# A change to a kernel

A Trainium2 kernel in Tile. Each change is traced through the code before it is run; then its result is given, and at the end why.

## The inputs

From the reference program:

~~~python
D_MODEL = 1024
BATCH = 1
SEQ = 512
DEPTH = 1
SSD_INNER = 2 * D_MODEL
SSD_HEAD_DIM = 64
SSD_HEADS = SSD_INNER // SSD_HEAD_DIM
SSD_GROUPS = 8
SSD_HEADS_PER_GROUP = SSD_HEADS // SSD_GROUPS
SSD_STATE = 128
SSD_CONV = 4
SSD_CHUNK = 128
SSD_CONV_DIM = SSD_INNER + 2 * SSD_GROUPS * SSD_STATE
SC_WIDTH = D_MODEL
SC_KERNEL = 3
N_EXPERTS = 64
TOP_K = 8
N_EXPERT_GROUPS = 8
TOPK_EXPERT_GROUPS = 4
D_EXPERT = 256
ROUTED_SCALE = 2.5
MOE_BLOCK = 128
LN_EPS = 1e-5
RMS_EPS = 1e-5
ALPHA = (2.0 * DEPTH) ** 0.25
BETA = (8.0 * DEPTH) ** -0.25
_IN_SIZES = (SSD_INNER, SSD_CONV_DIM, SSD_HEADS, SC_WIDTH, SC_WIDTH, SC_WIDTH, D_MODEL, D_MODEL)
IN_COLS = int(sum(_IN_SIZES))
IN_SPLITS = [int(v) for v in np.cumsum(_IN_SIZES)[:-1]]
kernel_name = "hybrid_ssd_shortconv_moe_block"
~~~

The reference program's inputs, by name, type and shape:

~~~text
x: float32 [1, 512, 1024]
c: float32 [1, 1024]
w_ada: float32 [1, 1024, 6144]
b_ada: float32 [1, 6144]
w_in: float32 [1, 1024, 11296]
ssd_conv_w: float32 [1, 4, 4096]
ssd_conv_b: float32 [1, 4096]
ssd_dt_bias: float32 [1, 32]
ssd_A_log: float32 [1, 32]
ssd_D: float32 [1, 32]
ssd_norm_w: float32 [1, 2048]
w_ssd_out: float32 [1, 2048, 1024]
sc_conv_w: float32 [1, 3, 1024]
w_sc_out: float32 [1, 1024, 1024]
w_o: float32 [1, 1024, 1024]
ln1_g: float32 [1, 1024]
ln1_b: float32 [1, 1024]
router_w: float32 [1, 1024, 64]
router_bias: float32 [1, 64]
w_gate: float32 [1, 64, 1024, 256]
w_up: float32 [1, 64, 1024, 256]
w_down: float32 [1, 64, 256, 1024]
sh_gate: float32 [1, 1024, 256]
sh_up: float32 [1, 1024, 256]
sh_down: float32 [1, 256, 1024]
ln2_g: float32 [1, 1024]
ln2_b: float32 [1, 1024]
~~~

## The kernel

This version passes the check below. Parts that the changes do not touch are left out, as marked.

~~~python
from contextlib import ExitStack
import concourse.bass as bass
import concourse.tile as tile
from concourse import mybir
from concourse._compat import with_exitstack
F32 = mybir.dt.float32
FR = mybir.dt.float32r
BF = mybir.dt.bfloat16
I32 = mybir.dt.int32
AF = mybir.ActivationFunctionType
OP = mybir.AluOpType
AX = mybir.AxisListType
PSUM = bass.MemoryType.PSUM
DRAM = bass.MemoryType.DRAM
T, D, P = 512, 1024, 128
KD = D // P
NT = T // P
NH, G, NS, HP = 32, 8, 128, 4
E, FE = 64, 256
ALPHA = 2.0 ** 0.25
EPS = 1e-5
NUNIT = 13
C_Z, C_X, C_B, C_C, C_DT = 0, 2048, 4096, 5120, 6144
C_SB, C_SC, C_SH, C_GA, C_GB = 6176, 7200, 8224, 9248, 10272
NCOL = 11296
@with_exitstack
def block_kernel(ctx: ExitStack, tc: tile.TileContext, a, out, dbg=None):
    nc = tc.nc
    dbg = dbg or {}
    V, S, PE, GP, SY = nc.vector, nc.scalar, nc.tensor, nc.gpsimd, nc.sync
    def dump(name, ap):
        if name in dbg:
            SY.dma_start(dbg[name], ap)
    const = ctx.enter_context(tc.tile_pool(name="const", bufs=1))
    up = ctx.enter_context(tc.tile_pool(name="units", bufs=NUNIT))
    dram = ctx.enter_context(tc.tile_pool(name="dram", bufs=1, space=DRAM))
    ps = ctx.enter_context(tc.tile_pool(name="ps", bufs=1, space=PSUM))
    def bank(tag, bufs, dt=F32):
        return ps.tile([P, 512], dt, name="ps_" + tag, tag=tag, bufs=bufs)
    def unit(shape, dt=F32):
        t_ = up.tile([P, 2048], dt, name="u", tag="u")
        if len(shape) == 1:
            return t_
        return t_.rearrange("p (a b) -> p a b", a=shape[0])
    def rw(x):
        return x.bitcast(F32)
    jp = const.tile([P, P], F32, name="jp")
    GP.iota(jp, pattern=[[1, P]], base=0, channel_multiplier=-1, allow_small_or_imprecise_dtypes=True)
    ident = const.tile([P, P], F32, name="ident")
    V.tensor_scalar(ident, jp, 0.0, None, op0=OP.is_equal)
    tri = const.tile([P, P], F32, name="tri")
    V.tensor_scalar(tri, jp, 0.0, None, op0=OP.is_ge)
    ones = const.tile([P, P], F32, name="ones")
    V.memset(ones, 1.0)
    ones_g = const.tile([P, P], F32, name="ones_g")
    V.memset(ones_g, 1.0 / 256.0)
    epsc = const.tile([P, 1], F32, name="epsc")
    V.memset(epsc, EPS)
    def transpose(o, i, n=P):
        return PE.transpose(o, i, ident[:n, :n])
    def matmul3(o, lh, ll, rh, rl, start, stop):
        PE.matmul(o, lh, rh, start=start, stop=False)
        PE.matmul(o, lh, rl, start=False, stop=False)
        PE.matmul(o, ll, rh, start=False, stop=stop)
    def rows_bcast(ap, n, parts=P):
        return bass.AP(tensor=ap.tensor, offset=ap.offset, ap=[[0, parts], [1, n]])
    cv = const.tile([P, P], F32, name="cv")
    SY.dma_start(cv[:8, :], a["c"].rearrange("o (k p) -> (o k) p", p=P))
    cps = bank("tr", 2)
    transpose(cps[:, :8], cv[:8, :], 8)
    cs = const.tile([P, KD], F32, name="cs")
    S.activation(cs, cps[:, :8], AF.Silu)
    x_sb = {}
    ada_cm = tc.tile_pool(name="adap", bufs=2)
    ada_p = ada_cm.__enter__()
    early = tc.tile_pool(name="early", bufs=1)
    ep = early.__enter__()
    for t in range(NT):
        if t % 2 == 0:
            xu = unit([2, D])
        x_sb[t] = xu[:, t % 2]
        SY.dma_start(x_sb[t], a["x"][0, t * P:(t + 1) * P, :])
    mod_d = dram.tile([12, 512], F32, name="mod_d")
    def ada(j0, pool, nm):
        acc = bank("pj", 3)
        for k in range(KD):
            w = unit([2048])
            SY.dma_start(w, a["w_ada"][0, k * P:(k + 1) * P, j0 * 512:(j0 + 4) * 512])
            for j in range(4):
                PE.matmul(acc[32 * j:32 * j + 1, :], cs[:, k:k + 1], w[:, j * 512:(j + 1) * 512],
                          start=(k == 0), stop=(k == KD - 1), tile_position=(0, 32 * j))
        res = pool.tile([P, 512], F32, name=nm, tag=nm)
        bada = pool.tile([P, 512], F32, name=nm, tag=nm)
        V.memset(res, 0.0)
        for j in range(4):
            SY.dma_start(bada[32 * j:32 * j + 1, :], a["b_ada"][:, (j0 + j) * 512:(j0 + j + 1) * 512])
            V.tensor_tensor(res[32 * j:32 * j + 1, :], acc[32 * j:32 * j + 1, :],
                            bada[32 * j:32 * j + 1, :], op=OP.add)
        return res
    def ada_rows(j0):
        res = ada(j0, wkp, "wk")
        for j in range(4):
            SY.dma_start(mod_d[j0 + j:j0 + j + 1, :], res[32 * j:32 * j + 1, :])
    m0 = ada(0, ada_p, "ada")
    mcol_ps = bank("tr", 2)
# ... lines 106 to 108 left out
    sh1 = const.tile([P, KD], F32, name="sh1")
    sc1 = const.tile([P, KD], F32, name="sc1")
# ... lines 111 to 113 left out
    def ln_stats(pool, src):
        st = pool.tile([P, 2, 6], F32, name="bst", bufs=2)
        for i in range(2):
            V.bn_stats(st[:, i, :], src[:, i * 512:(i + 1) * 512])
        mv = pool.tile([P, 2], F32, name="mv", bufs=2)
        V.bn_aggr(mv, st)
        rs = pool.tile([P, 1], F32, name="rs", bufs=2)
        S.activation(rs, mv[:, 1:2], AF.Sqrt, bias=epsc, scale=1.0)
        rstd = pool.tile([P, 1], F32, name="rstd", bufs=2)
        V.reciprocal(rstd, rs)
        return mv[:, 0:1], rstd
    hu = [(unit([4, T], FR), unit([4, T], FR)) for _ in range(2)]
    def hh(k):
        return hu[k // 4][0][:, k % 4, :]
    def hl(k):
        return hu[k // 4][1][:, k % 4, :]
    for t in range(NT):
        mu, rstd = ln_stats(ep, x_sb[t])
        V.tensor_scalar(x_sb[t], x_sb[t], mu, rstd, op0=OP.subtract, op1=OP.mult)
    wdt = ep.tile([P, KD, NH], F32, name="wdt")
    with nc.allow_non_contiguous_dma(reason="narrow columns"):
        SY.dma_start(wdt, a["w_in"][0, :, C_DT:C_DT + NH].rearrange("(k p) n -> p k n", p=P))
    dtp = bank("pj", 3)
    for k in range(KD):
        tp = bank("tr", 2)
        for t in range(NT):
            transpose(tp[:, t * P:(t + 1) * P], x_sb[t][:, k * P:(k + 1) * P])
        hr = ep.tile([P, T], F32, name="hr", bufs=4)
        V.tensor_scalar(hr, tp, sc1[:, k:k + 1], sh1[:, k:k + 1], op0=OP.mult, op1=OP.add)
        S.activation(hh(k), hr, AF.Copy)
        V.tensor_tensor(hl(k), hr, rw(hh(k)), op=OP.subtract)
# ... lines 145 to 147 left out
    dtb = ep.tile([P, NH], F32, name="dtb")
    SY.dma_start(dtb, rows_bcast(a["ssd_dt_bias"], NH))
    alog = ep.tile([P, NH], F32, name="alog")
    SY.dma_start(alog, rows_bcast(a["ssd_A_log"], NH))
    aneg = ep.tile([P, NH], F32, name="aneg")
    S.activation(aneg, alog, AF.Exp)
    V.tensor_scalar(aneg, aneg, -1.0, None, op0=OP.mult)
    dts = ep.tile([P, T], F32, name="dts")
# ... lines 156 to 159 left out
    dt = const.tile([P, NT, NH], F32, name="dt")
    V.tensor_reduce(dt, dtt.rearrange("p (t j h) -> p t h j", t=NT, j=4), axis=AX.X, op=OP.add)
    V.tensor_tensor(dt, dt, dtb[:, None, :].to_broadcast([P, NT, NH]), op=OP.add)
    u = ep.tile([P, NT, NH], F32, name="sp_u")
    S.activation(u, dt, AF.Abs)
    S.activation(u, u, AF.Exp, scale=-1.0)
    w1 = ep.tile([P, NT, NH], F32, name="sp_w")
    V.tensor_scalar(w1, u, 1.0, None, op0=OP.add)
    lw = ep.tile([P, NT, NH], F32, name="sp_l")
    S.activation(lw, w1, AF.Ln)
    er = ep.tile([P, NT, NH], F32, name="sp_e")
    V.tensor_scalar(er, w1, 1.0, None, op0=OP.subtract)
    V.tensor_tensor(er, u, er, op=OP.subtract)
    rc = ep.tile([P, NT, NH], F32, name="sp_r")
    V.reciprocal(rc, w1)
    V.tensor_tensor(er, er, rc, op=OP.mult)
    V.tensor_tensor(lw, lw, er, op=OP.add)
    V.scalar_tensor_tensor(dt, dt, 0.0, lw, op0=OP.max, op1=OP.add)
    dA = ep.tile([P, NT, NH], F32, name="dA")
# ... lines 179 to 182 left out
    acs = const.tile([P, NT, NH], F32, name="acs")
    V.tensor_copy(acs, cps2[:, :P].rearrange("p (t h) -> p t h", t=NT))
    cdec = const.tile([P, NT, NH], F32, name="cdec")
    S.activation(cdec, cps2[:, P:2 * P].rearrange("p (t h) -> p t h", t=NT), AF.Exp)
    sdec = const.tile([P, NT, NH], F32, name="sdec")
# ... lines 188 to 191 left out
    acT = ep.tile([P, P], F32, name="acT")
    V.tensor_copy(acT, atp[:, :P])
    acs_d = dram.tile([NT * NH, P], F32, name="acs_d")
# ... lines 195 to 197 left out
    vr = ep.tile([P, 2, P], F32, name="vr")
# ... lines 199 to 205 left out
    cw = const.tile([P, 4, 32], F32, name="cw")
    V.tensor_copy(cw, vps[:, :P].rearrange("p (k t) -> p k t", k=4))
    vec = const.tile([P, 72], F32, name="vec")
# ... lines 209 to 211 left out
    dall = ep.tile([P, NH], F32, name="dall")
    SY.dma_start(dall, rows_bcast(a["ssd_D"], NH))
    dcol = const.tile([P, 16], F32, name="dcol")
# ... lines 215 to 218 left out
    wsp = ctx.enter_context(tc.tile_pool(name="wsp", bufs=3))
    wkp = ctx.enter_context(tc.tile_pool(name="wk", bufs=6))
    work_cm = tc.tile_pool(name="work", bufs=1)
    work = work_cm.__enter__()
    def wk():
        return wkp.tile([P, T], F32, name="wk")
    def load_cols(w, c0, ncol):
        v = unit([2048])[:, :KD * ncol].rearrange("p (k n) -> p k n", k=KD)
        SY.dma_start(v, w[:, c0:c0 + ncol].rearrange("(k p) n -> p k n", p=P))
        return v
    def split(src):
        n = src.shape[1:]
        hi = wsp.tile([P, *n], FR, name="whi", tag="whi")
        lo = wsp.tile([P, *n], FR, name="wlo", tag="wlo")
        S.activation(hi, src, AF.Copy)
        V.tensor_tensor(lo, src, rw(hi), op=OP.subtract)
        return hi, lo
    def proj(src, o, xh, xl):
        hi, lo = split(src)
        for k in range(KD):
            matmul3(o, hi[:, k, :], lo[:, k, :], xh(k), xl(k), k == 0, k == KD - 1)
    class Cols:
        def __init__(self):
            self.r = {}
        def load(self, c0, n):
            v = load_cols(a["w_in"][0], c0, n * P)
            for i in range(n):
                self.r[c0 + i * P] = v[:, :, i * P:(i + 1) * P]
        def proj(self, c0, o):
            proj(self.r.pop(c0), o, hh, hl)
    win = Cols()
    yst, sst = {}, {}
    def ssd_load(g):
# ... lines 252 to 255 left out
        od = work.tile([P, 2, NT - 1, P], F32, name="od")
# ... lines 257 to 263 left out
    def ssd_proj(g):
        d = sst[g]
        for nm, c0, tl in (("x0", C_X + g * 256, 2 * g), ("x1", C_X + g * 256 + P, 2 * g + 1),
# ... lines 267 to 274 left out
            r = work.tile([P, T], F32, name="xbc", bufs=8)
# ... lines 276 to 278 left out
        for i in range(2):
            o = bank("pj", 3)
            win.proj(C_Z + g * 256 + i * P, o)
            r = work.tile([P, T], F32, name="zs", bufs=4)
# ... lines 283 to 285 left out
    def ssd_core(g):
# ... lines 287 to 292 left out
        def front(c):
            cs_ = slice(c * P, (c + 1) * P)
            last = c == NT - 1
            bc = work.tile([P, HP, P], F32, name="bc", bufs=2)
# ... lines 297 to 304 left out
            X = work.tile([P, HP, 64], F32, name="X", bufs=2)
            V.tensor_tensor(X, tp[:, 0:256].rearrange("p (h q) -> p h q", h=HP),
                            dt[:, c, hs, None].to_broadcast([P, HP, 64]), op=OP.mult)
            cbm = work.tile([P, P], F32, name="cbm", bufs=2)
            V.tensor_tensor(cbm, tp[:, 384:512], tri, op=OP.mult)
            Bt = Xd = None
            if not last:
                Bt = work.tile([P, P], F32, name="Bt", bufs=2)
                S.activation(Bt, tp[:, 256:384], AF.Copy)
                Xd = work.tile([P, HP, 64], F32, name="Xd", bufs=2)
                V.tensor_tensor(Xd, X, sdec[:, c, hs, None].to_broadcast([P, HP, 64]), op=OP.mult)
            e = work.tile([P, HP, P], F32, name="esc", bufs=2)
# ... lines 317 to 323 left out
        yt = work.tile([P, 2, NT, P], F32, name="yt", bufs=1)
        def back(c):
# ... lines 326 to 337 left out
            if c < NT - 1:
                PE.matmul(sp_[:, 0:256], Bt, Xd.rearrange("p h q -> p (h q)"), start=True, stop=True)
                Sn = work.tile([P, 256], F32, name="Sst", bufs=2)
# ... lines 341 to 363 left out
        for i in range(2):
            y = wk()
            V.scalar_tensor_tensor(y, x[i], dcol[:, 2 * g + i:2 * g + i + 1], yp[i], op0=OP.mult, op1=OP.add)
            V.tensor_tensor(y[:, P:], y[:, P:], yt[:, i, 1:].rearrange("p c l -> p (c l)"), op=OP.add)
            V.tensor_tensor(y, y, d["z%d" % i], op=OP.mult)
            sq = wk()
            S.activation(sq, y, AF.Square)
            PE.matmul(ssp, ones_g, sq, start=(i == 0), stop=(i == 1))
            gt.append(y)
        rr = wk()
        S.activation(rr, ssp, AF.Sqrt, bias=epsc, scale=1.0)
        V.reciprocal(rr, rr)
        for i in range(2):
            tl = 2 * g + i
            if tl % 4 == 0:
                d0 = (unit([4, T], FR), unit([4, T], FR))
                for q in range(4):
                    yst[tl + q] = (d0[0][:, q, :], d0[1][:, q, :])
            yh, yl = yst[tl]
            V.scalar_tensor_tensor(gt[i], gt[i], nw[:, tl:tl + 1], rr, op0=OP.mult, op1=OP.mult)
            S.activation(yh, gt[i], AF.Copy)
            V.tensor_tensor(yl, gt[i], rw(yh), op=OP.subtract)
        yield
    yau = [unit([4, T]) for _ in range(2)]
    def ya(j):
        return yau[j // 4][:, j % 4, :]
    def ya_part(qt):
        w = a["w_ssd_out"][0, qt * 512:(qt + 1) * 512]
        for j in range(KD):
            if j % 4 == 0:
                v = unit([4, 512])
                SY.dma_start(v, w[:, j * P:j * P + 512].rearrange("(k p) n -> p k n", p=P))
            o = bank("pj", 3)
            hi, lo = split(v[:, :, (j % 4) * P:(j % 4 + 1) * P])
            for k in range(4):
                yh, yl = yst[4 * qt + k]
                matmul3(o, hi[:, k, :], lo[:, k, :], yh, yl, k == 0, k == 3)
            if qt == 0:
                S.activation(ya(j), o, AF.Copy)
            else:
                V.tensor_tensor(ya(j), ya(j), o, op=OP.add)
            yield
    vst = {}
    def sc_conv(j):
        if j % 2 == 0:
            for base in (C_SC, C_SH, C_SB):
                win.load(base + j * P, 2)
        pc = bank("pj", 3)
        win.proj(C_SC + j * P, pc)
        c_sb = wk()
        S.activation(c_sb, pc, AF.Copy)
        yield
        ph = bank("pj", 3)
        win.proj(C_SH + j * P, ph)
        pr = wk()
        V.tensor_tensor(pr, ph, c_sb, op=OP.mult)
        uu = c_sb
        S.activation(uu, pr, AF.Copy, scale=scw[:, 2, j:j + 1])
        for s in (1, 2):
            V.scalar_tensor_tensor(uu[:, s:], pr[:, :T - s], scw[:, 2 - s, j:j + 1], uu[:, s:],
                                   op0=OP.mult, op1=OP.add)
        yield
        pb = bank("pj", 3)
        win.proj(C_SB + j * P, pb)
        V.tensor_tensor(uu, pb, uu, op=OP.mult)
        if j % 4 == 0:
            d0 = (unit([4, T], FR), unit([4, T], FR))
            for q in range(4):
                vst[j + q] = (d0[0][:, q, :], d0[1][:, q, :])
        vh, vl = vst[j]
        S.activation(vh, uu, AF.Copy)
        V.tensor_tensor(vl, uu, rw(vh), op=OP.subtract)
        yield
    def sc_all():
        for j in range(KD):
            yield from sc_conv(j)
    def drain(g):
        for _ in g:
            pass
    def zipper(*its):
        its = list(its)
        while its:
            for it in list(its):
                try:
                    next(it)
                except StopIteration:
                    its.remove(it)
    ssd_load(0)
    drain(ssd_proj(0))
    for g in range(1, G):
        ssd_load(g)
        its = [ssd_proj(g), ssd_core(g - 1)]
        if g % 2 and g > 1:
            its.append(ya_part(g // 2 - 1))
        zipper(*its)
        if g in (2, 4):
# ... lines 460 to 462 left out
    for _ in core:
        next(sc_g)
    work_cm.__exit__(None, None, None)
    late_cm = tc.tile_pool(name="late", bufs=1)
    late = late_cm.__enter__()
    drain(ya_part(3))
    drain(sc_g)
    mu_ = [(late.tile([P, 4, T], FR, name="mh", bufs=2), late.tile([P, 4, T], FR, name="ml", bufs=2))
           for _ in range(2)]
    for j in range(KD):
        if j % 2 == 0:
            win.load(C_GA + j * P, 2)
            win.load(C_GB + j * P, 2)
            v = load_cols(a["w_sc_out"][0], j * P, 256)
        pg = bank("pj", 3)
        win.proj(C_GA + j * P, pg)
        sg = wk()
        S.activation(sg, pg, AF.Sigmoid)
        V.tensor_tensor(ya(j), ya(j), sg, op=OP.mult)
        pg = bank("pj", 3)
        win.proj(C_GB + j * P, pg)
        sg = wk()
        S.activation(sg, pg, AF.Sigmoid)
        po = bank("pj", 3)
        proj(v[:, :, (j % 2) * P:(j % 2 + 1) * P], po, lambda k: vst[k][0], lambda k: vst[k][1])
        V.tensor_tensor(sg, po, sg, op=OP.mult)
        V.tensor_tensor(sg, sg, ya(j), op=OP.add)
        mh, ml = mu_[j // 4][0][:, j % 4, :], mu_[j // 4][1][:, j % 4, :]
        S.activation(mh, sg, AF.Copy)
        V.tensor_tensor(ml, sg, rw(mh), op=OP.subtract)
    if "mg" in dbg:
        for i in range(2):
            SY.dma_start(dbg["mg"][:, 4 * i:4 * i + 4, :], rw(mu_[i][0]))
    xr = [unit([2, D]) for _ in range(2)]
    def xrow(t):
        return xr[t // 2][:, t % 2]
    for t in range(NT):
        SY.dma_start(xrow(t), a["x"][0, t * P:(t + 1) * P, :])
    def bvec(src):
        v = late.tile([P, D], F32, name="bv", bufs=2)
        SY.dma_start(v, src)
        return v
    def mod_row(j):
        s2 = mod_d[j:j + 1, :]
        return bass.AP(tensor=s2.tensor, offset=s2.offset, ap=[[0, P], [1, D]])
    wo = []
    for q in range(4):
        r = unit([2, D])
        SY.dma_start(r, a["w_o"][0, q * 256:(q + 1) * 256, :].rearrange("(k p) n -> p k n", p=P))
        hi, lo = unit([2, D], FR), unit([2, D], FR)
        for i in range(2):
            S.activation(hi[:, i], r[:, i], AF.Copy)
            V.tensor_tensor(lo[:, i], r[:, i], rw(hi[:, i]), op=OP.subtract)
            wo.append((hi[:, i], lo[:, i]))
    g1b = bvec(mod_row(4))
    mixs = {}
    for t in range(NT):
        ts_ = slice(t * P, (t + 1) * P)
        for n in range(2):
            o = bank("pj", 3)
            ns_ = slice(n * 512, (n + 1) * 512)
            for k in range(KD):
                matmul3(o, mu_[k // 4][0][:, k % 4, ts_], mu_[k // 4][1][:, k % 4, ts_],
                        wo[k][0][:, ns_], wo[k][1][:, ns_], k == 0, k == KD - 1)
            tm = wk()
            V.tensor_tensor(tm, o, g1b[:, ns_], op=OP.mult)
            V.scalar_tensor_tensor(xrow(t)[:, ns_], xrow(t)[:, ns_], ALPHA, tm, op0=OP.mult, op1=OP.add)
    late_cm.__exit__(None, None, None)
    moe = ctx.enter_context(tc.tile_pool(name="moe", bufs=1))
    vecs = {}
    for nm, src in (("ln1_g", rows_bcast(a["ln1_g"], D)), ("ln1_b", rows_bcast(a["ln1_b"], D)),
                    ("sc2", mod_row(8)), ("sh2", mod_row(6))):
        if len(vecs) % 2 == 0:
            vu = unit([2, D])
        vecs[nm] = vu[:, len(vecs) % 2]
        SY.dma_start(vecs[nm], src)
    V.tensor_scalar(vecs["sc2"], vecs["sc2"], 1.0, None, op0=OP.add)
    h2_d = dram.tile([T, D], F32, name="h2_d")
    y_d = dram.tile([T * 8, D], F32, name="y_d")
    iota1 = moe.tile([P, P], BF, name="iota1")
    GP.iota(iota1, pattern=[[1, P]], base=1, channel_multiplier=0, allow_small_or_imprecise_dtypes=True)
    iota_e = moe.tile([P, E], F32, name="iota_e")
    GP.iota(iota_e, pattern=[[1, E]], base=0, channel_multiplier=0, allow_small_or_imprecise_dtypes=True)
    pcol = moe.tile([P, 1], F32, name="pcol")
    GP.iota(pcol, pattern=[[0, 1]], base=0, channel_multiplier=1, allow_small_or_imprecise_dtypes=True)
    stri = moe.tile([P, P], BF, name="stri")
    V.tensor_scalar(stri, jp, 0.0, None, op0=OP.is_gt)
    onesb = moe.tile([P, P], BF, name="onesb")
    V.memset(onesb, 1.0)
    identb = moe.tile([P, P], BF, name="identb")
    V.tensor_copy(identb, ident)
    glt = moe.tile([P, 8, 8], F32, name="glt")
    GP.iota(glt, pattern=[[1, 8], [-1, 8]], base=0, channel_multiplier=0, allow_small_or_imprecise_dtypes=True)
    V.tensor_scalar(glt, glt, 0.0, None, op0=OP.is_gt)
    rwt = moe.tile([P, KD, E], F32, name="rwt")
    SY.dma_start(rwt, a["router_w"][0].rearrange("(p k) e -> p k e", k=KD))
    rbias = moe.tile([P, E], F32, name="rbias")
    SY.dma_start(rbias, rows_bcast(a["router_bias"], E))
    selb = moe.tile([P, NT, E], BF, name="selb")
    posm = moe.tile([P, NT, E], F32, name="posm")
    gate = moe.tile([P, NT, E], F32, name="gate")
    krank = moe.tile([P, NT, E], F32, name="krank")
    NOTOK = 8192.0
    pay = moe.tile([P, NT, E, 12], BF, name="pay")
    V.memset(pay, 0.0)
    def fill_pay(dst, t):
        n = dst.shape[1]
        V.tensor_copy(dst[:, :, 0], pcol.to_broadcast([P, n]))
        V.memset(dst[:, :, 1], float(t * P))
        V.memset(dst[:, :, 2], -NOTOK)
        V.tensor_scalar(dst[:, :, 4], pcol.to_broadcast([P, n]), 8.0, None, op0=OP.mult)
        V.memset(dst[:, :, 5], float(t * 8 * P))
        V.memset(dst[:, :, 7], -NOTOK)
    for t in range(NT):
        fill_pay(pay[:, t], t)
    def split3(dst, g, tmp):
        V.tensor_copy(dst[..., 0], g)
        V.tensor_tensor(tmp, g, dst[..., 0], op=OP.subtract)
        V.tensor_copy(dst[..., 1], tmp)
        V.tensor_tensor(dst[..., 2], tmp, dst[..., 1], op=OP.subtract)
    def load_gu(wg, wu):
        us = []
        for q in range(2):
            r = unit([4, 512])
            for i, w in enumerate((wg, wu)):
                SY.dma_start(r[:, :, i * FE:(i + 1) * FE],
                             w.rearrange("(p k) n -> p k n", k=KD)[:, 4 * q:4 * q + 4, :])
            us.append(r)
        return us
    def load_d(wd):
        r = unit([2, D])
        SY.dma_start(r, wd.rearrange("(p k) n -> p k n", k=2))
        return r
    def split_gu(us):
        return [split(us[q // 2][:, 2 * (q % 2):2 * (q % 2) + 2, :]) for q in range(4)]
    def xsplit(src_ap, nm):
        hi = moe.tile([P, KD, P], FR, name="xth", bufs=2)
        lo = moe.tile([P, KD, P], FR, name="xtl", bufs=2)
        sv = src_ap.rearrange("p (d k) -> p k d", k=KD)
        tps = []
        for q in range(2):
            tp = bank("tr", 2)
            for k in range(4):
                transpose(tp[:, k * P:(k + 1) * P], sv[:, 4 * q + k, :])
            tv = tp.rearrange("p (k n) -> p k n", k=4)
            S.activation(hi[:, 4 * q:4 * q + 4, :], tv, AF.Copy)
            V.tensor_tensor(lo[:, 4 * q:4 * q + 4, :], tv, rw(hi[:, 4 * q:4 * q + 4, :]), op=OP.subtract)
            tps.append(tv)
        return hi, lo, tps
    def gateup(xh, xl, wgu):
        o = bank("pj", 3)
        for k in range(KD):
            wh, wl = wgu[k // 2]
            matmul3(o, xh[:, k, :], xl[:, k, :], wh[:, k % 2, :], wl[:, k % 2, :], k == 0, k == KD - 1)
        sg = moe.tile([P, FE], F32, name="sg", bufs=2)
        S.activation(sg, o[:, :FE], AF.Silu)
        act = moe.tile([P, FE], F32, name="act", bufs=2)
        V.tensor_tensor(act, sg, o[:, FE:], op=OP.mult)
        tp = bank("tr", 2)
        av = act.rearrange("p (f j) -> p j f", j=2)
        for j in range(2):
            transpose(tp[:, j * P:(j + 1) * P], av[:, j, :])
        ah = moe.tile([P, 2, P], FR, name="ah", bufs=2)
        al = moe.tile([P, 2, P], FR, name="al", bufs=2)
        tv = tp[:, :256].rearrange("p (j n) -> p j n", j=2)
        S.activation(ah, tv, AF.Copy)
        V.tensor_tensor(al, tv, rw(ah), op=OP.subtract)
        return ah, al
    def down(ah, al, wdn):
        os_ = []
        for n in range(2):
            o = bank("y", 2)
            for j in range(2):
                wh, wl = wdn[j]
                matmul3(o, ah[:, j, :], al[:, j, :], wh[:, n * 512:(n + 1) * 512],
                        wl[:, n * 512:(n + 1) * 512], j == 0, j == 1)
            os_.append(o)
        return os_
    sgu = None
    ras = [unit([2, D]) for _ in range(2)]
    def ra(t):
        return ras[t // 2][:, t % 2]
    shw = load_gu(a["sh_gate"][0], a["sh_up"][0])
    shd = load_d(a["sh_down"][0])
    for t in range(NT):
        r = xrow(t)
        mu, rstd = ln_stats(moe, r)
        V.tensor_scalar(r, r, mu, rstd, op0=OP.subtract, op1=OP.mult)
        GP.tensor_tensor(r, r, vecs["ln1_g"], op=OP.mult)
        V.tensor_tensor(r, r, vecs["ln1_b"], op=OP.add)
        if t == 0:
            dump("x1", r)
        V.tensor_scalar(ra(t), r, ALPHA, None, op0=OP.mult)
        mu, rstd = ln_stats(moe, r)
        V.tensor_scalar(r, r, mu, rstd, op0=OP.subtract, op1=OP.mult)
        V.tensor_tensor(r, r, vecs["sc2"], op=OP.mult)
        GP.tensor_tensor(r, r, vecs["sh2"], op=OP.add)
        SY.dma_start(h2_d[t * P:(t + 1) * P, :], r)
        xh, xl, tps = xsplit(r, t)
        hr = moe.tile([P, KD, P], F32, name="hrt", tag="ys", bufs=2)
        for q in range(2):
            V.tensor_copy(hr[:, 4 * q:4 * q + 4, :], tps[q])
        lp = bank("st", 1)
        for k in range(KD):
            PE.matmul(lp[:, :E], hr[:, k, :], rwt[:, k, :], start=(k == 0), stop=(k == KD - 1))
        sc = moe.tile([P, E], F32, name="r_sc", bufs=2)
        S.activation(sc, lp[:, :E], AF.Sigmoid)
        bi = moe.tile([P, E], F32, name="r_bi", bufs=1)
        V.tensor_tensor(bi, sc, rbias, op=OP.add)
        srt = moe.tile([P, 8, 8], F32, name="r_srt", bufs=1)
        for g in range(8):
            V.max(srt[:, g, :], bi[:, g * 8:(g + 1) * 8])
        gs = moe.tile([P, 8], F32, name="r_gs", bufs=1)
        V.tensor_tensor(gs, srt[:, :, 0], srt[:, :, 1], op=OP.add)
        gt = moe.tile([P, 8, 8], F32, name="r_gt", bufs=1)
        eq = moe.tile([P, 8, 8], F32, name="r_eq", bufs=1)
        a_, b_ = gs[:, None, :].to_broadcast([P, 8, 8]), gs[:, :, None].to_broadcast([P, 8, 8])
        V.tensor_tensor(gt, a_, b_, op=OP.is_gt)
        V.tensor_tensor(eq, a_, b_, op=OP.is_equal)
        V.tensor_tensor(eq, eq, glt, op=OP.mult)
        V.tensor_tensor(gt, gt, eq, op=OP.add)
        rk = moe.tile([P, 8], F32, name="r_rk", bufs=1)
        V.tensor_reduce(rk, gt, axis=AX.X, op=OP.add)
        V.tensor_scalar(rk, rk, 4.0, 2.0, op0=OP.is_lt, op1=OP.mult)
        V.tensor_scalar(rk, rk, 1.0, 1e38, op0=OP.subtract, op1=OP.mult)
        V.tensor_tensor(bi.rearrange("p (g i) -> p g i", g=8), bi.rearrange("p (g i) -> p g i", g=8),
                        rk[:, :, None].to_broadcast([P, 8, 8]), op=OP.min)
        top = moe.tile([P, 8], F32, name="r_top", bufs=1)
        V.max(top, bi)
        V.match_replace(bi, in_to_replace=top, in_values=bi, imm_value=-3e38)
        sel = moe.tile([P, E], F32, name="r_sel", bufs=1)
        V.tensor_scalar(sel, bi, -2e38, None, op0=OP.is_lt)
        V.tensor_copy(selb[:, t], sel)
        sm = moe.tile([P, 1], F32, name="r_sm", bufs=2)
        V.scalar_tensor_tensor(gate[:, t], sc, 1.0, sel, op0=OP.mult, op1=OP.mult, accum_out=sm)
        V.reciprocal(sm, sm)
        V.tensor_scalar(gate[:, t], gate[:, t], sm, 2.5, op0=OP.mult, op1=OP.mult)
        pp = bank("st", 1)
        for t2 in range(t + 1):
            PE.matmul(pp[:, :E], onesb if t2 < t else stri, selb[:, t2], start=(t2 == 0), stop=(t2 == t))
        V.scalar_tensor_tensor(posm[:, t], pp[:, :E], 1.0, sel, op0=OP.add, op1=OP.mult)
        sT = bank("tr", 2, BF)
        PE.transpose(sT[:E, :P], selb[:, t], identb)
        sTs = moe.tile([E, P], BF, name="r_sT", bufs=2)
        V.tensor_copy(sTs, sT[:E, :P])
        pk = bank("st", 1)
        PE.matmul(pk[:, :E], sTs, stri[:E, :E], start=True, stop=True)
        V.tensor_copy(krank[:, t], pk[:, :E])
        V.tensor_copy(pay[:, t, :, 6], krank[:, t])
        tmp = moe.tile([P, E], F32, name="r_tmp", bufs=1)
        split3(pay[:, t, :, 8:11], gate[:, t], tmp)
        ah, al = gateup(xh, xl, split_gu(shw))
        os_ = down(ah, al, [split(shd[:, j]) for j in range(2)])
        for n in range(2):
            ns_ = slice(n * 512, (n + 1) * 512)
            S.activation(r[:, ns_], os_[n], AF.Copy)
    g2u = unit([2, D])
    g2b = g2u[:, 0]
    SY.dma_start(g2b, mod_row(10))
    for t in range(NT):
        r = xrow(t)
        V.tensor_tensor(r, r, g2b, op=OP.mult)
        V.tensor_tensor(ra(t), ra(t), r, op=OP.add)
    cp = bank("st", 1)
    for t in range(NT):
        PE.matmul(cp[:, :E], onesb, selb[:, t], start=(t == 0), stop=(t == NT - 1))
    cnt = moe.tile([P, E], F32, name="cnt")
    V.tensor_copy(cnt, cp[:, :E])
    xtra = moe.tile([P, E], F32, name="xtra")
    V.tensor_scalar(xtra, cnt, 128.0, None, op0=OP.is_gt)
    for c in (256.0, 384.0):
        V.scalar_tensor_tensor(xtra, cnt, c, xtra, op0=OP.is_gt, op1=OP.add)
    xb = moe.tile([P, E], BF, name="xb")
# ... lines 736 to 738 left out
    xTs = moe.tile([E, P], BF, name="r_sT", bufs=2)
    V.tensor_copy(xTs, xT[:E, :P])
    sp0 = bank("st", 1)
    PE.matmul(sp0[:, :E], xTs, stri[:E, :E], start=True, stop=True)
    ostart = moe.tile([P, E], F32, name="ostart")
    V.tensor_copy(ostart, sp0[:, :E])
    oend = moe.tile([P, E], F32, name="oend")
    V.tensor_tensor(oend, ostart, xtra, op=OP.add)
    nov = moe.tile([P, 1], I32, name="nov")
    V.tensor_copy(nov, oend[:, E - 1:E])
    NXG = 2
    xgs = [moe.tile([P, D], F32, name="xg%d" % i) for i in range(NXG)]
    for xg in xgs:
        GP.memset(xg, 0.0)
    nblk = [0]
    def slots(pcols, pays):
        oh = moe.tile([P, NT, P], BF, name="oh", bufs=2)
        ip = bank("st", 1)
        for t in range(NT):
            V.tensor_scalar(oh[:, t], iota1, pcols(t), None, op0=OP.is_equal)
            PE.matmul(ip[:, :12], oh[:, t], pays(t), start=(t == 0), stop=(t == NT - 1))
        red = moe.tile([P, 3], F32, name="red", bufs=3)
        V.tensor_reduce(red, ip[:, :12].rearrange("p (a b) -> p a b", b=4), axis=AX.X, op=OP.add)
        idx = moe.tile([P, 2], I32, name="idx", bufs=3)
        V.tensor_scalar(idx, red[:, 0:2], NOTOK, None, op0=OP.add)
        xg = xgs[nblk[0] % NXG]
        nblk[0] += 1
        GP.indirect_dma_start(out=xg, out_offset=None, in_=h2_d[:, :],
                              in_offset=bass.IndirectOffsetOnAxis(ap=idx[:, 0:1], axis=0),
                              bounds_check=T - 1, oob_is_err=False)
        return xg, idx, red
    def expert(xg, idx, red, us, ud):
        xh, xl, _ = xsplit(xg, None)
        ah, al = gateup(xh, xl, split_gu(us))
        os_ = down(ah, al, [split(ud[:, j]) for j in range(2)])
        ys = moe.tile([P, D], F32, name="ys", tag="ys", bufs=2)
        for n in range(2):
            S.activation(ys[:, n * 512:(n + 1) * 512], os_[n], AF.Copy, scale=red[:, 2:3])
        GP.indirect_dma_start(out=y_d[:, :],
                              out_offset=bass.IndirectOffsetOnAxis(ap=idx[:, 1:2], axis=0),
                              in_=ys, in_offset=None, bounds_check=T * 8 - 1, oob_is_err=False)
    def eload(e):
        return load_gu(a["w_gate"][0, e], a["w_up"][0, e]), load_d(a["w_down"][0, e])
    for e in range(E):
        us, ud = eload(e)
        xg, idx, red = slots(lambda t: posm[:, t, e:e + 1], lambda t: pay[:, t, e, :])
        expert(xg, idx, red, us, ud)
    def overflow(o):
        m = moe.tile([P, E], F32, name="o_m", bufs=1)
        V.tensor_scalar(m, ostart, o, None, op0=OP.is_le)
        V.scalar_tensor_tensor(m, oend, o, m, op0=OP.is_gt, op1=OP.mult)
        scr = moe.tile([P, NT, E], F32, name="o_s", bufs=1)
        acc = moe.tile([P, 2], F32, name="o_a", bufs=1)
        V.scalar_tensor_tensor(scr[:, 0], m, 1.0, iota_e, op0=OP.mult, op1=OP.mult, accum_out=acc[:, 0:1])
        V.scalar_tensor_tensor(scr[:, 0], m, 1.0, ostart, op0=OP.mult, op1=OP.mult, accum_out=acc[:, 1:2])
        ei = moe.tile([P, 1], I32, name="o_e", bufs=1)
        V.tensor_copy(ei, acc[:, 0:1])
        off = moe.tile([P, 1], F32, name="o_o", bufs=1)
        V.tensor_scalar(off, o, acc[:, 1:2], 1.0, op0=OP.subtract, op1=OP.add)
        V.tensor_scalar(off, off, 128.0, None, op0=OP.mult)
        mb_ = m[:, None, :].to_broadcast([P, NT, E])
        v3 = moe.tile([P, 3, NT], F32, name="o_v", bufs=1)
        for i, src in enumerate((posm, krank, gate)):
            V.tensor_tensor(scr, src, mb_, op=OP.mult)
            V.tensor_reduce(v3[:, i], scr, axis=AX.X, op=OP.add)
        V.tensor_scalar(v3[:, 0], v3[:, 0], off, None, op0=OP.subtract)
        po = moe.tile([P, NT, 12], BF, name="o_p", bufs=1)
        V.tensor_copy(po, pay[:, :, 0, :])
        V.tensor_copy(po[:, :, 6], v3[:, 1])
        tmp = moe.tile([P, NT], F32, name="o_t", bufs=1)
        split3(po[:, :, 8:11], v3[:, 2], tmp)
        er = nc.values_load(ei[0:1, 0:1], engines=[mybir.EngineType.SP], min_val=0, max_val=E - 1)
        ds = bass.ds(er, 1)
        us = load_gu(a["w_gate"][0, ds].rearrange("o d f -> (o d) f"),
                     a["w_up"][0, ds].rearrange("o d f -> (o d) f"))
        ud = load_d(a["w_down"][0, ds].rearrange("o d f -> (o d) f"))
        xg, idx, red = slots(lambda t: v3[:, 0, t:t + 1], lambda t: po[:, t, :])
        expert(xg, idx, red, us, ud)
    ocur = moe.tile([P, 1], F32, name="ocur")
    V.memset(ocur, 0.0)
    nv = nc.values_load(nov[0:1, 0:1], min_val=0, max_val=32)
    with tc.For_i(0, nv, 1):
        overflow(ocur)
        V.tensor_scalar(ocur, ocur, 1.0, None, op0=OP.add)
    l2 = [unit([2, D])]
    ln2g, ln2b = l2[0][:, 0], l2[0][:, 1]
    SY.dma_start(ln2g, rows_bcast(a["ln2_g"], D))
    SY.dma_start(ln2b, rows_bcast(a["ln2_b"], D))
    g2u = unit([2, D])
    g2b = g2u[:, 0]
    SY.dma_start(g2b, mod_row(10))
    yv = y_d.rearrange("(t p k) d -> t p k d", t=NT, k=8)
    for t in range(NT):
        s_ = None
        for q in range(4):
            yr = unit([2, D])
            SY.dma_start(yr, yv[t][:, 2 * q:2 * q + 2, :])
            V.tensor_tensor(yr[:, 0], yr[:, 0], yr[:, 1], op=OP.add)
            if s_ is not None:
                V.tensor_tensor(yr[:, 0], yr[:, 0], s_, op=OP.add)
            s_ = yr[:, 0]
        V.tensor_tensor(s_, s_, g2b, op=OP.mult)
        V.tensor_tensor(s_, s_, ra(t), op=OP.add)
        mu, rstd = ln_stats(moe, s_)
        V.tensor_scalar(s_, s_, mu, rstd, op0=OP.subtract, op1=OP.mult)
        V.tensor_tensor(s_, s_, ln2g, op=OP.mult)
        V.tensor_tensor(s_, s_, ln2b, op=OP.add)
        SY.dma_start(out[0, t * P:(t + 1) * P, :], s_)
_INS = ["x", "c", "w_ada", "b_ada", "w_in", "ssd_conv_w", "ssd_conv_b", "ssd_dt_bias", "ssd_A_log", "ssd_D",
        "ssd_norm_w", "w_ssd_out", "sc_conv_w", "w_sc_out", "w_o", "ln1_g", "ln1_b", "router_w",
        "router_bias", "w_gate", "w_up", "w_down", "sh_gate", "sh_up", "sh_down", "ln2_g", "ln2_b"]
def kernel(**inputs):
# ... lines 851 to 855 left out
    for name in _INS:
        v = np.ascontiguousarray(inputs[name])
        arrays["in_%s_dram" % name] = v
        args[name] = nc.dram_tensor("in_%s_dram" % name, v.shape, mybir.dt.from_np(v.dtype),
                                    kind="ExternalInput").ap()
    out = nc.dram_tensor("out_0_dram", (1, T, D), F32, kind="ExternalOutput").ap()
    with tile.TileContext(nc) as tc:
        block_kernel(tc, args, out)
    r = run_bass_kernel_spmd(nc, [arrays], core_ids=[0])
    return r.results[0]["out_0_dram"]
~~~

## The check

Each version is built for the chip and then run in the instruction-level simulator with its race detector on. The run must end, and the outputs must be finite and agree with the reference within bounds. A version can fail by a data race, a semaphore race, a deadlock, NaN or inf, wrong values, a read of memory that it has not written, or a refusal by the build. The simulator fills memory that was never written with NaN and refuses most reads of bytes that still belong to an earlier tile. Tile gives a tile its slot at its first write; tiles of one tag take their slots in the order in which the code first writes them, while other ready work may be reordered; a deadlock over slots is found when the kernel is built.

## Change 1, to the kernel above

~~~diff
--- before.py
+++ after.py
@@ -20,6 +20,7 @@
 ALPHA = 2.0 ** 0.25
 EPS = 1e-5
 NUNIT = 13
+NOVS = 9
 C_Z, C_X, C_B, C_C, C_DT = 0, 2048, 4096, 5120, 6144
 C_SB, C_SC, C_SH, C_GA, C_GB = 6176, 7200, 8224, 9248, 10272
 NCOL = 11296
@@ -469,11 +470,11 @@
     drain(sc_g)
     mu_ = [(late.tile([P, 4, T], FR, name="mh", bufs=2), late.tile([P, 4, T], FR, name="ml", bufs=2))
            for _ in range(2)]
+    sgb = [unit([4, T]) for _ in range(2)]
     for j in range(KD):
         if j % 2 == 0:
             win.load(C_GA + j * P, 2)
             win.load(C_GB + j * P, 2)
-            v = load_cols(a["w_sc_out"][0], j * P, 256)
         pg = bank("pj", 3)
         win.proj(C_GA + j * P, pg)
         sg = wk()
@@ -481,15 +482,43 @@
         V.tensor_tensor(ya(j), ya(j), sg, op=OP.mult)
         pg = bank("pj", 3)
         win.proj(C_GB + j * P, pg)
-        sg = wk()
-        S.activation(sg, pg, AF.Sigmoid)
+        S.activation(sgb[j // 4][:, j % 4, :], pg, AF.Sigmoid)
+    def bvec(src):
+        v = late.tile([P, D], F32, name="bv", bufs=1)
+        SY.dma_start(v, src)
+        return v
+    def mod_row(j):
+        s2 = mod_d[j:j + 1, :]
+        return bass.AP(tensor=s2.tensor, offset=s2.offset, ap=[[0, P], [1, D]])
+    wo = []
+    scv = [load_cols(a["w_sc_out"][0], 0, 256)]
+    g1b = bvec(mod_row(4))
+    xr = []
+    for j in range(KD):
+        if j % 2 == 0:
+            if j + 2 < KD:
+                scv.append(load_cols(a["w_sc_out"][0], (j + 2) * P, 256))
+            v = scv[j // 2]
         po = bank("pj", 3)
         proj(v[:, :, (j % 2) * P:(j % 2 + 1) * P], po, lambda k: vst[k][0], lambda k: vst[k][1])
-        V.tensor_tensor(sg, po, sg, op=OP.mult)
+        sg = wk()
+        V.tensor_tensor(sg, po, sgb[j // 4][:, j % 4, :], op=OP.mult)
         V.tensor_tensor(sg, sg, ya(j), op=OP.add)
         mh, ml = mu_[j // 4][0][:, j % 4, :], mu_[j // 4][1][:, j % 4, :]
         S.activation(mh, sg, AF.Copy)
         V.tensor_tensor(ml, sg, rw(mh), op=OP.subtract)
+        if j % 2 == 0:
+            q = j // 2
+            r = unit([2, D])
+            SY.dma_start(r, a["w_o"][0, q * 256:(q + 1) * 256, :].rearrange("(k p) n -> p k n", p=P))
+            if q < 3:
+                hi, lo = unit([2, D], FR), unit([2, D], FR)
+            else:
+                hi, lo = late.tile([P, 2, D], FR, name="woh"), late.tile([P, 2, D], FR, name="wol")
+        i = j % 2
+        S.activation(hi[:, i], r[:, i], AF.Copy)
+        V.tensor_tensor(lo[:, i], r[:, i], rw(hi[:, i]), op=OP.subtract)
+        wo.append((hi[:, i], lo[:, i]))
     if "mg" in dbg:
         for i in range(2):
             SY.dma_start(dbg["mg"][:, 4 * i:4 * i + 4, :], rw(mu_[i][0]))
@@ -498,24 +527,14 @@
         return xr[t // 2][:, t % 2]
     for t in range(NT):
         SY.dma_start(xrow(t), a["x"][0, t * P:(t + 1) * P, :])
-    def bvec(src):
-        v = late.tile([P, D], F32, name="bv", bufs=2)
-        SY.dma_start(v, src)
-        return v
-    def mod_row(j):
-        s2 = mod_d[j:j + 1, :]
-        return bass.AP(tensor=s2.tensor, offset=s2.offset, ap=[[0, P], [1, D]])
-    wo = []
-    for q in range(4):
-        r = unit([2, D])
-        SY.dma_start(r, a["w_o"][0, q * 256:(q + 1) * 256, :].rearrange("(k p) n -> p k n", p=P))
-        hi, lo = unit([2, D], FR), unit([2, D], FR)
-        for i in range(2):
-            S.activation(hi[:, i], r[:, i], AF.Copy)
-            V.tensor_tensor(lo[:, i], r[:, i], rw(hi[:, i]), op=OP.subtract)
-            wo.append((hi[:, i], lo[:, i]))
-    g1b = bvec(mod_row(4))
-    mixs = {}
+    vecs = {}
+    for nm, src in (("ln1_g", rows_bcast(a["ln1_g"], D)), ("ln1_b", rows_bcast(a["ln1_b"], D)),
+                    ("sc2", mod_row(8)), ("sh2", mod_row(6))):
+        if len(vecs) % 2 == 0:
+            vu = unit([2, D])
+        vecs[nm] = vu[:, len(vecs) % 2]
+        SY.dma_start(vecs[nm], src)
+    GP.tensor_scalar(vecs["sc2"], vecs["sc2"], 1.0, None, op0=OP.add)
     for t in range(NT):
         ts_ = slice(t * P, (t + 1) * P)
         for n in range(2):
@@ -529,14 +548,6 @@
             V.scalar_tensor_tensor(xrow(t)[:, ns_], xrow(t)[:, ns_], ALPHA, tm, op0=OP.mult, op1=OP.add)
     late_cm.__exit__(None, None, None)
     moe = ctx.enter_context(tc.tile_pool(name="moe", bufs=1))
-    vecs = {}
-    for nm, src in (("ln1_g", rows_bcast(a["ln1_g"], D)), ("ln1_b", rows_bcast(a["ln1_b"], D)),
-                    ("sc2", mod_row(8)), ("sh2", mod_row(6))):
-        if len(vecs) % 2 == 0:
-            vu = unit([2, D])
-        vecs[nm] = vu[:, len(vecs) % 2]
-        SY.dma_start(vecs[nm], src)
-    V.tensor_scalar(vecs["sc2"], vecs["sc2"], 1.0, None, op0=OP.add)
     h2_d = dram.tile([T, D], F32, name="h2_d")
     y_d = dram.tile([T * 8, D], F32, name="y_d")
     iota1 = moe.tile([P, P], BF, name="iota1")
@@ -595,9 +606,10 @@
         return r
     def split_gu(us):
         return [split(us[q // 2][:, 2 * (q % 2):2 * (q % 2) + 2, :]) for q in range(4)]
-    def xsplit(src_ap, nm):
-        hi = moe.tile([P, KD, P], FR, name="xth", bufs=2)
-        lo = moe.tile([P, KD, P], FR, name="xtl", bufs=2)
+    def xsplit(src_ap, dst=None):
+        if dst is None:
+            dst = (moe.tile([P, KD, P], FR, name="xth", bufs=2), moe.tile([P, KD, P], FR, name="xtl", bufs=2))
+        hi, lo = dst
         sv = src_ap.rearrange("p (d k) -> p k d", k=KD)
         tps = []
         for q in range(2):
@@ -614,6 +626,8 @@
         for k in range(KD):
             wh, wl = wgu[k // 2]
             matmul3(o, xh[:, k, :], xl[:, k, :], wh[:, k % 2, :], wl[:, k % 2, :], k == 0, k == KD - 1)
+        return act_t(o)
+    def act_t(o):
         sg = moe.tile([P, FE], F32, name="sg", bufs=2)
         S.activation(sg, o[:, :FE], AF.Silu)
         act = moe.tile([P, FE], F32, name="act", bufs=2)
@@ -622,8 +636,8 @@
         av = act.rearrange("p (f j) -> p j f", j=2)
         for j in range(2):
             transpose(tp[:, j * P:(j + 1) * P], av[:, j, :])
-        ah = moe.tile([P, 2, P], FR, name="ah", bufs=2)
-        al = moe.tile([P, 2, P], FR, name="al", bufs=2)
+        aw = wkp.tile([P, 4, P], FR, name="wkr", tag="wk")
+        ah, al = aw[:, 0:2], aw[:, 2:4]
         tv = tp[:, :256].rearrange("p (j n) -> p j n", j=2)
         S.activation(ah, tv, AF.Copy)
         V.tensor_tensor(al, tv, rw(ah), op=OP.subtract)
@@ -638,30 +652,37 @@
                         wl[:, n * 512:(n + 1) * 512], j == 0, j == 1)
             os_.append(o)
         return os_
-    sgu = None
     ras = [unit([2, D]) for _ in range(2)]
     def ra(t):
         return ras[t // 2][:, t % 2]
+    def norm(r):
+        mu, rstd = ln_stats(moe, r)
+        nb = moe.tile([P, 1], F32, name="nb", bufs=2)
+        V.scalar_tensor_tensor(nb, mu, -1.0, rstd, op0=OP.mult, op1=OP.mult)
+        S.activation(r, r, AF.Identity, bias=nb, scale=rstd)
     shw = load_gu(a["sh_gate"][0], a["sh_up"][0])
     shd = load_d(a["sh_down"][0])
+    xts = []
     for t in range(NT):
         r = xrow(t)
-        mu, rstd = ln_stats(moe, r)
-        V.tensor_scalar(r, r, mu, rstd, op0=OP.subtract, op1=OP.mult)
-        GP.tensor_tensor(r, r, vecs["ln1_g"], op=OP.mult)
+        norm(r)
+        V.tensor_tensor(r, r, vecs["ln1_g"], op=OP.mult)
         V.tensor_tensor(r, r, vecs["ln1_b"], op=OP.add)
         if t == 0:
             dump("x1", r)
-        V.tensor_scalar(ra(t), r, ALPHA, None, op0=OP.mult)
-        mu, rstd = ln_stats(moe, r)
-        V.tensor_scalar(r, r, mu, rstd, op0=OP.subtract, op1=OP.mult)
+        S.activation(ra(t), r, AF.Copy, scale=ALPHA)
+        norm(r)
         V.tensor_tensor(r, r, vecs["sc2"], op=OP.mult)
-        GP.tensor_tensor(r, r, vecs["sh2"], op=OP.add)
+        V.tensor_tensor(r, r, vecs["sh2"], op=OP.add)
         SY.dma_start(h2_d[t * P:(t + 1) * P, :], r)
-        xh, xl, tps = xsplit(r, t)
+        if t % 2 == 0:
+            xu = (unit([2, D], FR), unit([2, D], FR))
+        xt = [u_[:, t % 2].rearrange("p (k n) -> p k n", k=KD) for u_ in xu]
+        xh, xl, tps = xsplit(r, xt)
+        xts.append((xh, xl))
         hr = moe.tile([P, KD, P], F32, name="hrt", tag="ys", bufs=2)
         for q in range(2):
-            V.tensor_copy(hr[:, 4 * q:4 * q + 4, :], tps[q])
+            S.activation(hr[:, 4 * q:4 * q + 4, :], tps[q], AF.Copy)
         lp = bank("st", 1)
         for k in range(KD):
             PE.matmul(lp[:, :E], hr[:, k, :], rwt[:, k, :], start=(k == 0), stop=(k == KD - 1))
@@ -711,18 +732,27 @@
         V.tensor_copy(pay[:, t, :, 6], krank[:, t])
         tmp = moe.tile([P, E], F32, name="r_tmp", bufs=1)
         split3(pay[:, t, :, 8:11], gate[:, t], tmp)
-        ah, al = gateup(xh, xl, split_gu(shw))
-        os_ = down(ah, al, [split(shd[:, j]) for j in range(2)])
-        for n in range(2):
-            ns_ = slice(n * 512, (n + 1) * 512)
-            S.activation(r[:, ns_], os_[n], AF.Copy)
     g2u = unit([2, D])
     g2b = g2u[:, 0]
     SY.dma_start(g2b, mod_row(10))
-    for t in range(NT):
-        r = xrow(t)
-        V.tensor_tensor(r, r, g2b, op=OP.mult)
-        V.tensor_tensor(ra(t), ra(t), r, op=OP.add)
+    so = [bank("pj", 3) for _ in range(3)] + [bank("st", 1)]
+    for q, (wh, wl) in enumerate(split_gu(shw)):
+        for t in range(NT):
+            for k in (2 * q, 2 * q + 1):
+                matmul3(so[t], xts[t][0][:, k, :], xts[t][1][:, k, :], wh[:, k % 2, :], wl[:, k % 2, :],
+                        k == 0, k == KD - 1)
+    sas = [act_t(so[t]) for t in range(NT)]
+    wdn = [split(shd[:, j]) for j in range(2)]
+    for t in range(NT):
+        os_ = down(*sas[t], wdn)
+        for n in range(2):
+            ns_ = slice(n * 512, (n + 1) * 512)
+            tm = wk()
+            V.tensor_tensor(tm, os_[n], g2b[:, ns_], op=OP.mult)
+            GP.tensor_tensor(ra(t)[:, ns_], ra(t)[:, ns_], tm, op=OP.add)
+    dump("posm", posm)
+    dump("gate", gate)
+    dump("krank", krank)
     cp = bank("st", 1)
     for t in range(NT):
         PE.matmul(cp[:, :E], onesb, selb[:, t], start=(t == 0), stop=(t == NT - 1))
@@ -745,7 +775,7 @@
     oend = moe.tile([P, E], F32, name="oend")
     V.tensor_tensor(oend, ostart, xtra, op=OP.add)
     nov = moe.tile([P, 1], I32, name="nov")
-    V.tensor_copy(nov, oend[:, E - 1:E])
+    V.tensor_scalar(nov, oend[:, E - 1:E], float(NOVS), 0.0, op0=OP.subtract, op1=OP.max)
     NXG = 2
     xgs = [moe.tile([P, D], F32, name="xg%d" % i) for i in range(NXG)]
     for xg in xgs:
@@ -768,7 +798,7 @@
                               bounds_check=T - 1, oob_is_err=False)
         return xg, idx, red
     def expert(xg, idx, red, us, ud):
-        xh, xl, _ = xsplit(xg, None)
+        xh, xl, _ = xsplit(xg)
         ah, al = gateup(xh, xl, split_gu(us))
         os_ = down(ah, al, [split(ud[:, j]) for j in range(2)])
         ys = moe.tile([P, D], F32, name="ys", tag="ys", bufs=2)
@@ -816,6 +846,9 @@
         expert(xg, idx, red, us, ud)
     ocur = moe.tile([P, 1], F32, name="ocur")
     V.memset(ocur, 0.0)
+    for o in range(NOVS):
+        overflow(ocur)
+        V.tensor_scalar(ocur, ocur, 1.0, None, op0=OP.add)
     nv = nc.values_load(nov[0:1, 0:1], min_val=0, max_val=32)
     with tc.For_i(0, nv, 1):
         overflow(ocur)
~~~

### Trace

1. Hunks in order.
- `NOVS = 9`: new constant.
- Gate loop: two new units `sgb` (tag "u", 13 slots) hold the GB sigmoids; the `w_sc_out` load leaves this loop.
- New second loop: `scv` prefetch, `bv` bufs=1, `w_o` load and split inside it; q=3 hi/lo go to `late` (`woh`, `wol`).
- `vecs` moves before the mix loop; the `sc2` add goes to GP.
- `xsplit` takes `dst`; `act_t` is split off; `ah`/`al` share one `wkp` tile, tag "wk".
- Router loop: `norm` on ScalarE, transposed h2 kept in units `xu`, `hr` copy on S.
- Shared expert batched: `so` = 3 "pj" banks and 1 "st" bank, q outer, t inner.
- `nov` = max(oend − 9, 0); nine static `overflow` calls.

2. First loop, tag "u". Live: `hu` 4 (read until the GB projection at j=7), `yau` 2, `vst` 4 (now read only in the second loop): 10. j=0: GA and GB loads take slots 11 and 12, and `sgb[0]` takes 13 at its first write. j=2: the new GA waits for GA(0,1), released after `split` at j=1; GB likewise. No cycle so far.

3. j=4. `sgb[0]` is read only in the second loop, so it stays: 11 held. GA(4,5) and GB(4,5) are first written before `sgb[1]` in code order and take the last two slots once the j=2,3 pair is released. Then `S.activation(sgb[1][:, 0, :], pg, AF.Sigmoid)` needs a 14th slot. Which can be freed?
- GA(4,5) is freed when `split` at j=5 reads its second half; GB(4,5) likewise.
- That `split` is an S Copy and a V subtract. It needs "whi"/"wlo" slots (3 each, freed by the matmuls of earlier projections) and not the j=4 sigmoid.
- Other ready work may be reordered, so `split` for GA j=5 can be placed ahead of the blocked sigmoid. The tag order holds: `whi` writes go GA4, GB4, GA5, and GB4's matmuls only need a "pj" bank.
GA(4,5) is released, `sgb[1]` gets it. Possible, through reordering only.

4. j=5 to 7: held are 10 + 2 = 12, leaving one rotating slot. GB(4,5) holds it until its j=5 split. GA(6,7) takes it next. GB(6,7) needs GA(6,7) freed, which needs `split` for GA j=7. The "whi" order in code is GA6, GB6, GA7, GB7. Tiles of one tag are first written in code order, so `whi` of GA7 comes after `whi` of GB6. `whi` of GB6 is written by `S.activation(hi, src, AF.Copy)` reading GB(6,7), which has no slot yet.

5. Can another "u" tile be freed to break this?
- `hu`: all four are read by the j=7 projections. Held.
- `vst`: read by `proj(..., po, ...)` in the second loop, whose `split` writes "whi" later in order, and whose `scv` units come after GB(6,7) in "u" order. Held.
- `yau[0]`, `sgb[0]`: last read at j=3 of the second loop, after `po`. Held.
- `yau[1]`, `sgb[1]`: held as well.
- Is the count right? `hu = [(unit, unit) for _ in range(2)]` is 4. `vst` gets a pair at j=0 and j=4 of `sc_conv`: 4. `yau` is 2, `sgb` 2, GA(6,7) 1: 13 = `NUNIT`.
- Against the old code: 10 held plus GA, GB and `v` made exactly 13 per pair of j, consistent with the constant.

6. Could GB(6,7) get in before `sgb[1]` takes a slot? The "u" order is `sgb[0]`, GA23, GB23, GA45, GB45, `sgb[1]`, GA67, GB67, as slots are given at first write and `sgb[1]` is first written at j=4. It precedes both, so GB(6,7) is the 14th live tile on every schedule. The cycle: the GB(6,7) DMA waits for a "u" slot; the only candidate, GA(6,7), waits for split GA7; that waits in "whi" order for split GB6; that waits for the GB(6,7) DMA. Anything still live from the left-out lines of `ssd_load` and the lines near 460 could only add to the count; they are not needed for this. This is a slot deadlock.

7. Second loop, briefly. `hu` would be free. Held: `yau` 2, `sgb` 2, `vst` 4 = 8. j=0: `scv0`, `scv1`, `r0`, hi, lo make 13. j=2: `scv2` takes `scv0`'s slot, `r1` takes `r0`'s; hi1 needs a slot, from `scv1` after split j=3 or from `yau[0]`/`sgb[0]` after j=3. lo1 likewise. This too leans on reordering; j=3's merge does not depend on hi1, so it is resolvable. `xr = []` is overwritten before use.

8. Shared expert. `split_gu(shw)` traces four splits with "whi" bufs=3. The fourth waits for q=0's tile, released after q=0's matmuls over all t, which need only `so` banks and `xts`. `so` uses 3 "pj" and 1 "st", each group alone in its bank with `start` at k=0; `pk`, the previous "st" tile, is released by the `krank` copy. "wk": four `aw` (4×128×4 = 2048 B, same size as [P, 512] f32) plus `tm`: 5 or 6 of 6; `sg`/`act` live in `moe`. The `wdn` splits wait for q=1, q=2 tiles, freed by the matmuls. No cycle.

9. Router loop "u" count: `xr` 2, `vecs` 2, `ras` 2, `shw` 2, `shd` 1, `xu` 4 = 13. `shw` and `shd` are written before `ras[0]`; `wo` units are freed by the mix matmuls. `g2u` waits for `xr` or `vecs`, freed at the end of t=3. It fits with none to spare.

10. Operands. `GP.tensor_tensor(ra, ra, tm)` and the GP `sc2` add touch SBUF only. `norm`: `rstd*r + (−mu*rstd)` equals the old form, with fp32 [P,1] pointers. `hr` is read from PSUM by ScalarE, which has access.

11. Static overflow. For o ≥ `oend[E-1]`, `m` is 0, so `off` = 128(o+1) and `v3[:,0]` is negative; no `iota1` match, `idx` = 8192 exceeds both bounds and is skipped, and `xg` was memset. `ocur` ends at 9, and the loop runs the remaining `nov` trips.

12. Weighing. The cycle of steps 4 to 6 rests on printed lines and on the first-write order within tags "u" and "whi"; it holds on every schedule and comes earliest among the changed code. The tight counts of steps 7 and 9 lie behind it. The forecast is a slot deadlock found when the kernel is built.

Verdict before the run: it deadlocks (chance of passing: 7 in 100).

### Result

The version deadlocked.

~~~text
DeadlockException: Deadlock detected!
Tile u_5295 (needed by I-5296, InstDMACopy from kernel.py::228) is waiting for a slot of tag 'u' (without tag= or offset=, a tile's tag is its name) of pool 'units' (bufs=13); all of that tag's slots are held by u_168, u_169, u_170, u_171, u_373, u_374, u_3985, u_3986, u_4602, u_4603, u_4907, u_4908, u_5293.
If the tiles on a line above must be live at the same time, raise bufs= for their tag or give some of them another tag.
  line 895, in kernel: with tile.TileContext(nc) as tc:
~~~

## Trying a fix

Steps 4 to 6 found it: `u_5295` is GB(6,7), `u_5293` GA(6,7), `u_4907` and `u_4908` are `sgb`, with ten others filling `bufs=13`. The sigmoids can get storage outside `units`; trading places with `woh`/`wol` leaves `late`'s total unchanged.

~~~diff
--- before.py
+++ after.py
@@ -471,5 +471,5 @@
     mu_ = [(late.tile([P, 4, T], FR, name="mh", bufs=2), late.tile([P, 4, T], FR, name="ml", bufs=2))
            for _ in range(2)]
-    sgb = [unit([4, T]) for _ in range(2)]
+    sgb = [late.tile([P, 4, T], F32, name="sgb", bufs=2) for _ in range(2)]
     for j in range(KD):
         if j % 2 == 0:
@@ -512,8 +512,5 @@
             r = unit([2, D])
             SY.dma_start(r, a["w_o"][0, q * 256:(q + 1) * 256, :].rearrange("(k p) n -> p k n", p=P))
-            if q < 3:
-                hi, lo = unit([2, D], FR), unit([2, D], FR)
-            else:
-                hi, lo = late.tile([P, 2, D], FR, name="woh"), late.tile([P, 2, D], FR, name="wol")
+            hi, lo = unit([2, D], FR), unit([2, D], FR)
         i = j % 2
         S.activation(hi[:, i], r[:, i], AF.Copy)
~~~

The gate loop then holds 10 units plus a rotating three. In the second loop at j=6, `yau[1]`, `vst`, six `wo` units, `scv[3]` and `r` make 13; `hi` and `lo` wait for releases at j=7, whose split and projection need no new unit. `late` stays at 52 KiB. The main risks are the scheduler's reordering there and the so far unreached router and shared-expert code, whose counts close exactly. Chance of passing: 77 in 100.

The patched version passed the check.

The pass confirms that moving `sgb` out of "u" ends the cycle and that the untouched hunks stand; the patched version was not run on a chip, and no hunk was tested alone. The patch cures the fault for the check. It gives up the own tiles of `woh`/`wol`: the q=3 split waits for j=7 releases. Loading GA and GB of one j into one unit is another place, not run. "Counts close exactly" is false of the router loop: it holds 12 of 13 in code order.

## Why change 1 failed

Tiles of one tag are first written in code order; the rule comes from the check's description. A slot whose release stands behind the waiting tile in another tag's write order is therefore never freed, unless another slot of the waiting tile's tag can come free for it. Before the change the GB sigmoid went to `wk()` and was used up in the same trip, so 10 held units plus GA, GB and `v` made exactly 13.

On a chip. The build stops while the instructions are being ordered, so no program exists and nothing reaches a chip.

The trace in hindsight. The forecast was right; steps 4 to 6 decided it. That both `sgb` tiles are among the holders settles step 3: the j=4 squeeze resolves.

Step 9 is false in its total of 13, in that `g2u` must wait, and in "none to spare": `xr[0]` holds t=0 and t=1 and is last read at t=1, before the second `xu` pair is written, so in code order the router loop holds 12 units, and `g2u` can take the thirteenth slot. In step 10, what ScalarE reads from PSUM is `tps`; `hr` is the SBUF tile that it writes.

Step 7's count, with `sgb` in "u", was not run: the patched version keeps `sgb` in `late`. No second fault was named, and the code of steps 8, 10 and 11 stands unchanged in the patched version, which passed. No finding rested on left-out lines.

To carry over. When a loop is split and its results are parked in tiles of a shared tag until the second loop, count that tag's live tiles on each trip against `bufs`. For each holder, check whether its release needs the waiting tile, by data or through the write order of any tag.
